# Staging of the input activations in a two-layer S5/HGRN2/GLA block kernel, with the slot budgets of its on-chip pools

A Trainium2 kernel in Tile, reviewed for correctness before it was run.

## The reference

~~~python
import math
import jax, jax.numpy as jnp
from jax import lax
import numpy as np
D_MODEL = 1024
BATCH = 1
SEQ = 512
DEPTH = 2
MIX_WIDTH = D_MODEL
S5_WIDTH = MIX_WIDTH // 2
S5_GROUP_DIM = 16
S5_GROUPS = S5_WIDTH // S5_GROUP_DIM
S5_STATE = 64
S5_DT_MIN = 1e-3
S5_DT_MAX = 1e-1
HG_WIDTH = MIX_WIDTH - S5_WIDTH
HG_HEADS = 4
HG_HEAD_DIM = HG_WIDTH // HG_HEADS
GLA_HEADS = 4
GLA_KEY_WIDTH = D_MODEL // 2
GLA_VALUE_WIDTH = D_MODEL
GLA_DK = GLA_KEY_WIDTH // GLA_HEADS
GLA_DV = GLA_VALUE_WIDTH // GLA_HEADS
GLA_GATE_RANK = 16
GLA_GATE_NORM = 16.0
CHUNK = 64
FFN_HIDDEN = -(-8 * D_MODEL // (3 * 256)) * 256
N_EVEN = (DEPTH + 1) // 2
N_ODD = DEPTH // 2
EVEN_IN = S5_WIDTH + 4 * HG_WIDTH
ODD_IN = 2 * GLA_KEY_WIDTH + 2 * GLA_VALUE_WIDTH
N_MOD = 6
EPS = 1e-6
kernel_name = "hybrid_s5_hgrn2_gla_adaln_block"
def rms_norm(x, g):
    xf = x.astype(jnp.float32)
    y = xf * lax.rsqrt(jnp.mean(xf * xf, axis=-1, keepdims=True) + EPS)
    return (y * g.astype(jnp.float32)).astype(x.dtype)
def modulate(h, shift, scale):
    return h * (1 + scale[:, None, :]) + shift[:, None, :]
def _linear_recurrence_combine(e_i, e_j):
    a_i, b_i = e_i
    a_j, b_j = e_j
    return a_j * a_i, a_j * b_i + b_j
def chunk_gated_linear(q, k, v, log_g):
    bsz, seq, heads, dk = q.shape
    dv = v.shape[-1]
    n_chunks = seq // CHUNK
    def to_chunks(t):
        t = t.astype(jnp.float32).reshape(bsz, n_chunks, CHUNK, heads, t.shape[-1])
        return t.transpose(1, 0, 3, 2, 4)
    causal = jnp.tril(jnp.ones((CHUNK, CHUNK), dtype=bool))
    def step(state, inp):
        qc, kc, vc, gc = inp
        cum = jnp.cumsum(gc, axis=2)
        o_inter = jnp.einsum('bhik,bhkv->bhiv', qc * jnp.exp(cum), state)
        diff = cum[:, :, :, None, :] - cum[:, :, None, :, :]
        decay = jnp.exp(jnp.where(causal[:, :, None], diff, -jnp.inf))
        scores = jnp.einsum('bhik,bhjk,bhijk->bhij', qc, kc, decay)
        o_intra = jnp.einsum('bhij,bhjv->bhiv', scores, vc)
        last = cum[:, :, -1:, :]
        new_state = (jnp.exp(last[:, :, 0, :])[..., None] * state
                     + jnp.einsum('bhjk,bhjv->bhkv', kc * jnp.exp(last - cum), vc))
        return new_state, o_inter + o_intra
    state0 = jnp.zeros((bsz, heads, dk, dv), jnp.float32)
    _, o = lax.scan(step, state0, (to_chunks(q), to_chunks(k), to_chunks(v), to_chunks(log_g)))
    return o.transpose(1, 0, 3, 2, 4).reshape(bsz, seq, heads, dv)
def s5_mixer(u, lam_re, lam_im, b_re, b_im, c_re, c_im, d_skip, log_step, w_glu, b_glu):
    f32 = jnp.float32
    bsz, seq, _ = u.shape
    uf = u.astype(f32).reshape(bsz, seq, S5_GROUPS, S5_GROUP_DIM)
    lam = lax.complex(lam_re.astype(f32), lam_im.astype(f32))
    delta = jnp.exp(log_step.astype(f32))[:, None]
    lam_bar = jnp.exp(lam * delta)
    b_mat = lax.complex(b_re.astype(f32), b_im.astype(f32))
    b_bar = ((lam_bar - 1.0) / lam)[:, :, None] * b_mat
    bu = jnp.einsum('gph,blgh->blgp', b_bar, uf)
    a = jnp.broadcast_to(lam_bar, (1, seq, S5_GROUPS, S5_STATE))
    _, states = lax.associative_scan(_linear_recurrence_combine, (a, bu), axis=1)
    c_mat = lax.complex(c_re.astype(f32), c_im.astype(f32))
    y = (jnp.einsum('ghp,blgp->blgh', c_mat, states).real
         + d_skip.astype(f32).reshape(S5_GROUPS, S5_GROUP_DIM) * uf)
    y = jax.nn.gelu(y.reshape(bsz, seq, S5_WIDTH))
    return y * jax.nn.sigmoid(y @ w_glu.astype(f32) + b_glu.astype(f32))
def hgrn2_mixer(q_raw, f_raw, i_raw, g_raw, lower_bound, norm_g):
    f32 = jnp.float32
    bsz, seq, _ = q_raw.shape
    shp = (bsz, seq, HG_HEADS, HG_HEAD_DIM)
    f_pre = f_raw.astype(f32)
    lb = lower_bound.astype(f32)
    forget = lb + (1 - lb) * jax.nn.sigmoid(f_pre)
    key = (1 - lb) * jax.nn.sigmoid(-f_pre)
    query = jax.nn.silu(q_raw.astype(f32))
    o = chunk_gated_linear(query.reshape(shp), key.reshape(shp), i_raw.reshape(shp),
                           jnp.log(forget).reshape(shp))
    o = rms_norm(o, norm_g) * jax.nn.silu(g_raw.astype(f32).reshape(shp))
    return o.reshape(bsz, seq, HG_WIDTH)
def gla_mixer(h, w_in, w_a1, w_a2, b_a, norm_g):
    f32 = jnp.float32
    bsz, seq, _ = h.shape
    kshp = (bsz, seq, GLA_HEADS, GLA_DK)
    vshp = (bsz, seq, GLA_HEADS, GLA_DV)
    z = h @ w_in
    q, k, v, r = jnp.split(z, [GLA_KEY_WIDTH, 2 * GLA_KEY_WIDTH, 2 * GLA_KEY_WIDTH + GLA_VALUE_WIDTH], axis=-1)
    log_a = jax.nn.log_sigmoid(((h @ w_a1) @ w_a2 + b_a).astype(f32)) / GLA_GATE_NORM
    o = chunk_gated_linear(q.astype(f32).reshape(kshp) * (GLA_DK ** -0.5), k.reshape(kshp),
                           v.reshape(vshp), log_a.reshape(kshp))
    o = rms_norm(o, norm_g) * jax.nn.silu(r.astype(f32).reshape(vshp))
    return o.reshape(bsz, seq, GLA_VALUE_WIDTH)
def swiglu(h, w1, w3, w2):
    return (jax.nn.silu(h @ w1) * (h @ w3)) @ w2
def setup_inputs(seed: int = 0) -> dict:
    key = jax.random.key(seed)
    keys = list(jax.random.split(key, 32))
    def nrm(shape, scale):
        return scale * jax.random.normal(keys.pop(), shape, jnp.float32)
    D = D_MODEL
    inp = {}
    inp['x'] = nrm((BATCH, SEQ, D), 1.0)
    inp['c'] = nrm((BATCH, D), 1.0)
    inp['ada_w'] = nrm((DEPTH, D, N_MOD * D), 0.5 * D ** -0.5)
    inp['ada_b'] = nrm((DEPTH, N_MOD * D), 0.02)
    inp['norm_mix_g'] = 1.0 + nrm((DEPTH, D), 0.02)
    inp['norm_ffn_g'] = 1.0 + nrm((DEPTH, D), 0.02)
    inp['ev_w_in'] = nrm((N_EVEN, D, EVEN_IN), D ** -0.5)
    inp['ev_w_out'] = nrm((N_EVEN, MIX_WIDTH, D), MIX_WIDTH ** -0.5)
    inp['s5_lam_re'] = -0.5 * (1.0 + nrm((N_EVEN, S5_GROUPS, S5_STATE), 0.01))
    n_idx = jnp.arange(S5_STATE, dtype=jnp.float32)
    inp['s5_lam_im'] = math.pi * n_idx * (1.0 + nrm((N_EVEN, S5_GROUPS, S5_STATE), 0.01))
    inp['s5_b_re'] = nrm((N_EVEN, S5_GROUPS, S5_STATE, S5_GROUP_DIM), (2 * S5_GROUP_DIM) ** -0.5)
    inp['s5_b_im'] = nrm((N_EVEN, S5_GROUPS, S5_STATE, S5_GROUP_DIM), (2 * S5_GROUP_DIM) ** -0.5)
    inp['s5_c_re'] = nrm((N_EVEN, S5_GROUPS, S5_GROUP_DIM, S5_STATE), S5_STATE ** -0.5)
    inp['s5_c_im'] = nrm((N_EVEN, S5_GROUPS, S5_GROUP_DIM, S5_STATE), S5_STATE ** -0.5)
    inp['s5_d'] = nrm((N_EVEN, S5_WIDTH), 1.0)
    inp['s5_log_step'] = jax.random.uniform(keys.pop(), (N_EVEN, S5_GROUPS), jnp.float32,
                                            minval=math.log(S5_DT_MIN), maxval=math.log(S5_DT_MAX))
    inp['s5_w_glu'] = nrm((N_EVEN, S5_WIDTH, S5_WIDTH), S5_WIDTH ** -0.5)
    inp['s5_b_glu'] = nrm((N_EVEN, S5_WIDTH), 0.02)
    inp['hg_lb_logits'] = nrm((DEPTH + 1, HG_WIDTH), 0.1)
    inp['hg_norm_g'] = 1.0 + nrm((N_EVEN, HG_HEAD_DIM), 0.02)
    inp['od_w_in'] = nrm((N_ODD, D, ODD_IN), D ** -0.5)
    inp['od_w_a1'] = nrm((N_ODD, D, GLA_GATE_RANK), D ** -0.5)
    inp['od_w_a2'] = nrm((N_ODD, GLA_GATE_RANK, GLA_KEY_WIDTH), GLA_GATE_RANK ** -0.5)
    inp['od_b_a'] = nrm((N_ODD, GLA_KEY_WIDTH), 0.02)
    inp['gla_norm_g'] = 1.0 + nrm((N_ODD, GLA_DV), 0.02)
    inp['od_w_out'] = nrm((N_ODD, GLA_VALUE_WIDTH, D), GLA_VALUE_WIDTH ** -0.5)
    inp['ffn_w1'] = nrm((DEPTH, D, FFN_HIDDEN), D ** -0.5)
    inp['ffn_w3'] = nrm((DEPTH, D, FFN_HIDDEN), D ** -0.5)
    inp['ffn_w2'] = nrm((DEPTH, FFN_HIDDEN, D), FFN_HIDDEN ** -0.5)
    inp['final_norm_g'] = 1.0 + nrm((D,), 0.02)
    return inp
def reference(x, c, ada_w, ada_b, norm_mix_g, norm_ffn_g, ev_w_in, ev_w_out,
              s5_lam_re, s5_lam_im, s5_b_re, s5_b_im, s5_c_re, s5_c_im, s5_d, s5_log_step,
              s5_w_glu, s5_b_glu, hg_lb_logits, hg_norm_g, od_w_in, od_w_a1, od_w_a2, od_b_a,
              gla_norm_g, od_w_out, ffn_w1, ffn_w3, ffn_w2, final_norm_g):
    lower_bounds = jnp.cumsum(jax.nn.softmax(hg_lb_logits.astype(jnp.float32), axis=0), axis=0)
    cond = jax.nn.silu(c)
    for layer in range(DEPTH):
        mod = cond @ ada_w[layer] + ada_b[layer]
        shift_m, scale_m, gate_m, shift_f, scale_f, gate_f = jnp.split(mod, N_MOD, axis=-1)
        h = modulate(rms_norm(x, norm_mix_g[layer]), shift_m, scale_m)
        if layer % 2 == 0:
            e = layer // 2
            z = h @ ev_w_in[e]
            u, hq, hf, hi, hg = jnp.split(
                z, [S5_WIDTH, S5_WIDTH + HG_WIDTH, S5_WIDTH + 2 * HG_WIDTH, S5_WIDTH + 3 * HG_WIDTH], axis=-1)
            y_a = s5_mixer(u, s5_lam_re[e], s5_lam_im[e], s5_b_re[e], s5_b_im[e], s5_c_re[e],
                           s5_c_im[e], s5_d[e], s5_log_step[e], s5_w_glu[e], s5_b_glu[e])
            y_b = hgrn2_mixer(hq, hf, hi, hg, lower_bounds[layer], hg_norm_g[e])
            mixed = jnp.concatenate([y_a, y_b], axis=-1).astype(x.dtype) @ ev_w_out[e]
        else:
            o = layer // 2
            y_c = gla_mixer(h, od_w_in[o], od_w_a1[o], od_w_a2[o], od_b_a[o], gla_norm_g[o])
            mixed = y_c.astype(x.dtype) @ od_w_out[o]
        x = x + gate_m[:, None, :] * mixed
        h = modulate(rms_norm(x, norm_ffn_g[layer]), shift_f, scale_f)
        x = x + gate_f[:, None, :] * swiglu(h, ffn_w1[layer], ffn_w3[layer], ffn_w2[layer])
    return rms_norm(x, final_norm_g)
_drawn_inputs = setup_inputs
def setup_inputs(seed=0):
    import zlib
    import numpy as np
    out = dict(_drawn_inputs(seed))
    spreads = {}
    factors = {'norm_mix_g': 5.869,
     'norm_ffn_g': 7.446,
     's5_lam_re': 64.0,
     's5_lam_im': 56.664,
     's5_b_re': 64.0,
     's5_b_im': 64.0,
     's5_c_re': 64.0,
     's5_c_im': 64.0,
     's5_log_step': 62.232,
     's5_b_glu': 64.0,
     'hg_lb_logits': 8.0,
     'hg_norm_g': 8.0,
     'od_b_a': 26.493,
     'gla_norm_g': 34.858,
     'final_norm_g': 7.843}
    for name, (base, spread) in spreads.items():
        noise = np.random.default_rng([zlib.crc32(name.encode()), seed]).standard_normal(out[name].shape)
        drawn = base * np.exp(spread * noise) if base else spread * noise
        out[name] = __import__('jax').numpy.asarray(drawn.astype(out[name].dtype))
    for name, factor in factors.items():
        out[name] = (out[name] * factor).astype(out[name].dtype)
    return out
~~~

## The kernel before

This version deadlocked:

~~~text
DeadlockException: Deadlock detected!
Tile xps4_162 (needed by I-163, InstMatmult from kernel.py::141) is waiting for a slot of tag 'mm' of pool 'pm' (bufs=4); all of that tag's slots are held by xps0_138, xps1_144, xps2_150, xps3_156.
Tile xtok3_92 (needed by I-93, InstDMACopy from kernel.py::82) is waiting for a slot of tag 'ar' of pool 'ap' (bufs=3); all of that tag's slots are held by xtok0_86, xtok1_88, xtok2_90.
Tile whi_u3_1066 (needed by I-1067, InstActivation from kernel.py::61) is waiting for a slot of tag 'whi' of pool 'wp' (bufs=3); all of that tag's slots are held by whi_u0_484, whi_u1_678, whi_u2_872.
Tile raw_hg0_1434 (needed by I-1435, InstDMACopy from kernel.py::145) is waiting for a slot of tag 'raw' of pool 'wp' (bufs=4); all of that tag's slots are held by raw_hf0_1258, raw_hq0_1295, raw_hv0_1329, raw_u3_1064.
If the tiles on a line above must be live at the same time, raise bufs= for their tag or give some of them another tag.
  line 766, in kernel: with tile.TileContext(nc) as tc:
~~~

~~~python
import math
from contextlib import ExitStack
import concourse.bass as bass
import concourse.tile as tile
from concourse import mybir
from concourse._compat import with_exitstack
F32 = mybir.dt.float32
F32R = mybir.dt.float32r
U32 = mybir.dt.uint32
AF = mybir.ActivationFunctionType
ALU = mybir.AluOpType
AX = mybir.AxisListType
P = 128
D = 1024
T = 512
KT = D // P
NB = T // P
HID = 2816
S5W = 512
EPS = 1e-6
LEVELS = (64, 32, 16, 8, 4, 2, 1)
MAGIC = 12582912.0
TWO_PI = 6.2831850051879883
PI2_A = 6.28125
PI2_B = 0.0019350051879882812
PI2_C = 3.0199e-07
@with_exitstack
def trunk(
    ctx: ExitStack,
    tc: tile.TileContext,
    x, c, ada_w, ada_b, norm_mix_g, norm_ffn_g, ev_w_in, ev_w_out,
    s5_lam_re, s5_lam_im, s5_b_re, s5_b_im, s5_c_re, s5_c_im, s5_d, s5_log_step,
    s5_w_glu, s5_b_glu, hg_lb_logits, hg_norm_g, od_w_in, od_w_a1, od_w_a2, od_b_a,
    gla_norm_g, od_w_out, ffn_w1, ffn_w3, ffn_w2, final_norm_g,
    cst, lmask, out,
):
    nc = tc.nc
    x = x[0]
    out = out[0]
    cp = ctx.enter_context(tc.tile_pool(name="cp", bufs=1))
    wp = ctx.enter_context(tc.tile_pool(name="wp", bufs=3))
    xp = ctx.enter_context(tc.tile_pool(name="xp", bufs=1))
    hp = ctx.enter_context(tc.tile_pool(name="hp", bufs=2))
    tp = ctx.enter_context(tc.tile_pool(name="tp", bufs=35))
    ap = ctx.enter_context(tc.tile_pool(name="ap", bufs=2))
    sp = ctx.enter_context(tc.tile_pool(name="sp", bufs=4))
    pm = ctx.enter_context(tc.tile_pool(name="pm", bufs=4, space=bass.MemoryType.PSUM))
    pa = ctx.enter_context(tc.tile_pool(name="pa", bufs=4, space=bass.MemoryType.PSUM))
    def tt(name, shape=(P, T), dtype=F32):
        return tp.tile(list(shape), dtype, tag="t", name=name)
    def sm(name, shape, dtype=F32, bufs=4):
        return sp.tile(list(shape), dtype, name=name, tag=name, bufs=bufs)
    def const(name, shape, dtype=F32):
        return cp.tile(list(shape), dtype, name=name, tag=name)
    def mm_ps(name, shape=(P, T)):
        return pm.tile(list(shape), F32, tag="mm", name=name)
    def ax_ps(name, shape=(P, T)):
        return pa.tile(list(shape), F32, tag="ax", name=name)
    V, A, G, PE = nc.vector, nc.scalar, nc.gpsimd, nc.tensor
    def act(o, i, f, **kw):
        A.activation(out=o, in_=i, func=f, **kw)
    def ttv(e, o, a, b, op):
        e.tensor_tensor(out=o, in0=a, in1=b, op=op)
    def tsv(e, o, a, s1, op0, s2=None, op1=None):
        if s2 is None:
            e.tensor_scalar(out=o, in0=a, scalar1=s1, scalar2=None, op0=op0)
        else:
            e.tensor_scalar(out=o, in0=a, scalar1=s1, scalar2=s2, op0=op0, op1=op1)
    def stt(o, a, s, b, op0, op1):
        V.scalar_tensor_tensor(out=o, in0=a, scalar=s, in1=b, op0=op0, op1=op1)
    cs = const("cs", [P, 260])
    nc.sync.dma_start(out=cs, in_=cst)
    ident = cs[:, 0:P]
    cidx = cs[:, P : 2 * P]
    mhalf = [cs[:, 256:257], cs[:, 257:258]]
    mpar = [cs[:, 258:259], cs[:, 259:260]]
    rows2 = const("rows2", [32, P])
    nc.sync.dma_start(out=rows2[0:8, :], in_=c.rearrange("o (k p) -> (o k) p", p=P))
    xtok = []
    for b in range(NB):
        xb = ap.tile([P, D], F32, tag="ar", name=f"xtok{b}", bufs=3)
        nc.sync.dma_start(out=xb, in_=x[b * P : (b + 1) * P, :])
        xtok.append(xb)
    rows1 = const("rows1", [P, P])
    nc.sync.dma_start(out=rows1[0:96, :], in_=ada_b.rearrange("l (k p) -> (l k) p", p=P))
    nc.sync.dma_start(out=rows1[96:112, :], in_=norm_mix_g.rearrange("l (k p) -> (l k) p", p=P))
    nc.sync.dma_start(out=rows1[112:128, :], in_=norm_ffn_g.rearrange("l (k p) -> (l k) p", p=P))
    nc.scalar.dma_start(out=rows2[12:16, :], in_=s5_b_glu.rearrange("o (k p) -> (o k) p", p=P))
    nc.scalar.dma_start(out=rows2[16:28, :], in_=hg_lb_logits.rearrange("o (k p) -> (o k) p", p=P))
    nc.scalar.dma_start(out=rows2[28:32, :], in_=od_b_a.rearrange("o (k p) -> (o k) p", p=P))
    nc.scalar.dma_start(out=rows2[8:12, :], in_=s5_d.rearrange("o (k p) -> (o k) p", p=P))
    prow = const("prow", [16, 4, P])
    nc.scalar.dma_start(out=prow[:, 0, :], in_=s5_lam_re[0].rearrange("(j g) p -> j (g p)", g=2))
    nc.scalar.dma_start(out=prow[:, 1, :], in_=s5_lam_im[0].rearrange("(j g) p -> j (g p)", g=2))
    lsrow = const("lsrow", [16, 2])
    nc.scalar.dma_start(out=lsrow, in_=s5_log_step[0].rearrange("(j g) -> j g", g=2))
    drow = const("drow", [16, 32])
    nc.scalar.dma_start(out=drow, in_=s5_d[0].rearrange("(j c) -> j c", c=32))
    ones = const("ones", [P, P])
    G.memset(ones, 1.0)
    rmask = const("rmask", [P, T])
    G.memset(rmask, 1.0)
    G.memset(rmask[:, 0:T:P], 0.0)
    epsc = const("epsc", [P, 1])
    G.memset(epsc, EPS)
    hpic = const("hpic", [P, 1])
    G.memset(hpic, math.pi / 2)
    cols1 = const("cols1", [P, P])
    cols2 = const("cols2", [P, 32])
    cond = const("cond", [P, KT])
    mod = const("mod", [P, 2, 48])
    gsc = const("gsc", [P, 4, KT])
    tps = ax_ps("tps")
    PE.transpose(tps[:, 0:32], rows2, ident[0:32, 0:32])
    V.tensor_copy(out=cols2, in_=tps[:, 0:32])
    act(cond, cols2[:, 0:8], AF.Silu)
    tps = ax_ps("tps")
    PE.transpose(tps[:, 0:P], rows1, ident)
    V.tensor_copy(out=cols1, in_=tps[:, 0:P])
    def ada(l, i):
        acc = ap.tile([P, D], F32, tag="acc", name=f"acc{l}{i}", bufs=2)
        for k in range(KT):
            wr = ap.tile([P, D], F32, tag="ar", name=f"ar{l}{i}{k}", bufs=3)
            nc.sync.dma_start(out=wr, in_=ada_w[l, k * P : (k + 1) * P, i * D : (i + 1) * D])
            if k == 0:
                tsv(V, acc, wr, cond[:, 0:1], ALU.mult)
            else:
                stt(acc, wr, cond[:, k : k + 1], acc, ALU.mult, ALU.add)
        fp = ax_ps(f"fold{l}{i}")
        for m in range(KT):
            PE.matmul(fp[:, m : m + 1], lhsT=acc[:, m * P : (m + 1) * P], rhs=ones[:, 0:1], start=True, stop=True)
        ttv(V, mod[:, l, i * 8 : i * 8 + 8], fp[:, 0:8], cols1[:, l * 48 + i * 8 : l * 48 + i * 8 + 8], ALU.add)
        if i in (1, 4):
            q = l * 2 + i // 4
            g = cols1[:, 96 + (i // 4) * 16 + l * 8 : 96 + (i // 4) * 16 + l * 8 + 8]
            stt(gsc[:, q, :], mod[:, l, i * 8 : i * 8 + 8], 1.0, g, ALU.add, ALU.mult)
    xT = [xp.tile([P, T], F32, name=f"x{m}", tag=f"x{m}") for m in range(KT)]
    for m in range(KT):
        ps = mm_ps(f"xps{m}")
        for b in range(NB):
            PE.transpose(ps[:, b * P : (b + 1) * P], xtok[b][:, m * P : (m + 1) * P], ident)
        act(xT[m], ps, AF.Copy)
    def wload(src, nk, name):
        raw = wp.tile([P, nk, P], F32, tag="raw", name=f"raw_{name}", bufs=4)
        nc.sync.dma_start(out=raw, in_=src.rearrange("(k p) n -> p k n", p=P))
        hi = wp.tile([P, nk, P], F32R, tag="whi", name=f"whi_{name}", bufs=3)
        act(hi, raw, AF.Copy)
        lo = wp.tile([P, nk, P], F32R, tag="wlo", name=f"wlo_{name}", bufs=3)
        ttv(V, lo, raw, hi.bitcast(F32), ALU.subtract)
        return hi, lo
    def split(e, src, name):
        hi = tt(f"hi_{name}", dtype=F32R)
        lo = tt(f"lo_{name}", dtype=F32R)
        act(hi, src, AF.Copy)
        ttv(e, lo, src, hi.bitcast(F32), ALU.subtract)
        return hi, lo
    def proj(ps, parts, acts):
        n = sum(p[2] for p in parts)
        i = 0
        for hi, lo, nk in parts:
            for k in range(nk):
                ah, al = acts[i]
                PE.matmul(ps, lhsT=hi[:, k, :], rhs=ah, start=(i == 0), stop=False)
                PE.matmul(ps, lhsT=hi[:, k, :], rhs=al, start=False, stop=False)
                i += 1
                PE.matmul(ps, lhsT=lo[:, k, :], rhs=ah, start=False, stop=(i == n))
    def proj_tok(ps, hi, lo, acts):
        for b in range(NB):
            o = ps[:, b, :]
            s = slice(b * P, (b + 1) * P)
            for k in range(KT):
                ah, al = acts[k]
                PE.matmul(o, lhsT=ah[:, s], rhs=hi[:, k, :], start=(k == 0), stop=False)
                PE.matmul(o, lhsT=ah[:, s], rhs=lo[:, k, :], start=False, stop=False)
                PE.matmul(o, lhsT=al[:, s], rhs=hi[:, k, :], start=False, stop=(k == KT - 1))
    def norm_mod(q, l, base, name):
        acc = tt(f"na_{name}")
        act(acc, xT[0], AF.Square)
        last = None
        for m in range(1, KT):
            sq = tt(f"nsq_{name}{m}")
            act(sq, xT[m], AF.Square)
            if m < KT - 1:
                ttv(G, acc, acc, sq, ALU.add)
            else:
                last = sq
        st = ax_ps(f"nst_{name}")
        for b in range(NB):
            s = slice(b * P, (b + 1) * P)
            PE.matmul(st[:, b : b + 1], lhsT=acc[:, s], rhs=ones[:, 0:1], start=True, stop=False)
            PE.matmul(st[:, b : b + 1], lhsT=last[:, s], rhs=ones[:, 0:1], start=False, stop=True)
        rs = sm("nrs", [P, NB])
        act(rs, st[:, 0:NB], AF.Sqrt, scale=1.0 / D, bias=epsc)
        V.reciprocal(out=rs, in_=rs)
        dg = tt(f"ndg_{name}", (P, NB, P))
        for b in range(NB):
            tsv(V, dg[:, b, :], ident, rs[:, b : b + 1], ALU.mult)
        rb = ax_ps(f"nrb_{name}", (P, NB, P))
        for b in range(NB):
            PE.matmul(rb[:, b, :], lhsT=ones, rhs=dg[:, b, :], start=True, stop=True)
        rb = rb.rearrange("p b t -> p (b t)")
        hh = hp.tile([P, KT, T], F32R, tag="h", name=f"hhi_{name}", bufs=2)
        hl = hp.tile([P, KT, T], F32R, tag="h", name=f"hlo_{name}", bufs=2)
        res = []
        for m in range(KT):
            hf = tt(f"hf_{name}{m}")
            ttv(V, hf, xT[m], rb, ALU.mult)
            act(hf, hf, AF.Identity, scale=gsc[:, q, m : m + 1], bias=mod[:, l, base + m : base + m + 1])
            act(hh[:, m, :], hf, AF.Copy)
            ttv(G if m % 2 else V, hl[:, m, :], hf, hh[:, m, :].bitcast(F32), ALU.subtract)
            res.append((hh[:, m, :], hl[:, m, :]))
        return res
    def residual(ps, m, gate):
        stt(xT[m], ps, gate, xT[m], ALU.mult, ALU.add)
    msk = const("msk", [P, len(LEVELS) * 64], U32)
    nc.scalar.dma_start(out=msk, in_=lmask)
    def core(name, Q, K, lg, vw, dv):
        cum = tt(f"cum_{name}")
        V.tensor_tensor_scan(out=cum, data0=rmask, data1=lg, initial=0.0, op0=ALU.mult, op1=ALU.add)
        sc = tt(f"sc_{name}", (P, NB, P))
        ps = ax_ps(f"dgp_{name}", (P, NB, P))
        for w in range(NB):
            s = slice(w * P, (w + 1) * P)
            PE.matmul(ps[:, w, :], lhsT=K[:, s], rhs=Q[:, s], start=True, stop=True)
        ttv(V, sc, ps, ident.unsqueeze(1).to_broadcast([P, NB, P]), ALU.mult)
        for li, b in enumerate(LEVELS):
            n = T // (2 * b)
            X = tt(f"X_{name}{b}")
            xv = X.rearrange("p (n b) -> p n b", b=2 * b)
            cv = cum.rearrange("p (n b) -> p n b", b=2 * b)
            qv = Q.rearrange("p (n b) -> p n b", b=2 * b)
            kv = K.rearrange("p (n b) -> p n b", b=2 * b)
            ref = cv[:, :, b - 1 : b].to_broadcast([P, n, b])
            ttv(G, xv[:, :, b:], cv[:, :, b:], ref, ALU.subtract)
            ttv(G, xv[:, :, :b], ref, cv[:, :, :b], ALU.subtract)
            act(X, X, AF.Exp)
            ttv(V, xv[:, :, b:], xv[:, :, b:], qv[:, :, b:], ALU.mult)
            ttv(V, xv[:, :, :b], xv[:, :, :b], kv[:, :, :b], ALU.mult)
            ps = ax_ps(f"lv_{name}{b}", (P, NB, 64))
            nb = 64 // b
            for w in range(NB):
                PE.matmul(
                    ps[:, w, :].rearrange("p (n b) -> p n b", b=b),
                    lhsT=X[:, w * P : (w + 1) * P],
                    rhs=xv[:, w * nb : (w + 1) * nb, b:], start=True, stop=True,
                )
            V.copy_predicated(
                out=sc.rearrange("p w (n b) -> p (w n) b", b=2 * b)[:, :, b:],
                mask=msk[:, li * 64 : (li + 1) * 64].unsqueeze(1).to_broadcast([P, NB, 64])
                .rearrange("p w (n b) -> p w n b", b=b),
                data=ps.rearrange("p w (n b) -> p (w n) b", b=b),
            )
        e0 = tt(f"e0_{name}")
        act(e0, cum, AF.Exp)
        el = sm("el", [P, NB])
        V.tensor_copy(out=el, in_=e0[:, P - 1 : T : P])
        ttv(G, e0, e0, Q, ALU.mult)
        kh = tt(f"kh_{name}", (P, 3, P))
        c3 = cum[:, 0 : 3 * P].rearrange("p (w t) -> p w t", t=P)
        ttv(G, kh, c3[:, :, P - 1 : P].to_broadcast([P, 3, P]), c3, ALU.subtract)
        act(kh, kh, AF.Exp)
        ttv(G, kh, kh, K[:, 0 : 3 * P].rearrange("p (w t) -> p w t", t=P), ALU.mult)
        ps = ax_ps(f"kht_{name}", (P, 3, P))
        for w in range(3):
            PE.transpose(ps[:, w, :], kh[:, w, :], ident)
        kt = tt(f"kT_{name}", (P, 3, P))
        act(kt, ps, AF.Copy)
        st = [None]
        for w in range(3):
            ps = ax_ps(f"st_{name}{w}", (P, dv))
            PE.matmul(ps, lhsT=kt[:, w, :], rhs=vw(w), start=True, stop=True)
            S = sm(f"S{dv}", [P, dv], bufs=4)
            if w == 0:
                V.tensor_copy(out=S, in_=ps)
            else:
                stt(S, st[w], el[:, w : w + 1], ps, ALU.mult, ALU.add)
            st.append(S)
        wp_ = T // dv
        os = []
        for w0 in range(0, NB, wp_):
            po = ax_ps(f"o_{name}{w0}", (P, wp_, dv))
            for w in range(w0, w0 + wp_):
                o = po[:, w - w0, :]
                PE.matmul(o, lhsT=sc[:, w, :], rhs=vw(w), start=True, stop=(w == 0))
                if w:
                    PE.matmul(o, lhsT=e0[:, w * P : (w + 1) * P], rhs=st[w], start=False, stop=True)
            os.append((po, range(w0, w0 + wp_)))
        return os
    def head_out(name, os, gate, dv):
        ss = sm("ss", [P, NB])
        junk = tt(f"jk_{name}", (P, T))
        for po, ws in os:
            for i, w in enumerate(ws):
                act(junk[:, 0:dv], po[:, i, :], AF.Square, accum_out=ss[:, w : w + 1])
        rs = sm("hrs", [P, NB])
        act(rs, ss, AF.Ln, scale=1.0 / dv, bias=epsc)
        act(rs, rs, AF.Exp, scale=-0.5)
        ys = []
        for po, ws in os:
            y = tt(f"y_{name}{ws[0]}", (P, len(ws), dv))
            for i, w in enumerate(ws):
                stt(y[:, i, :], po[:, i, :], rs[:, w : w + 1], gate(w), ALU.mult, ALU.mult)
            for i, w in enumerate(ws):
                ys.append(y[:, i, :])
        res = []
        for v in range(dv // P):
            ps = ax_ps(f"yT_{name}{v}")
            for w in range(NB):
                PE.transpose(ps[:, w * P : (w + 1) * P], ys[w][:, v * P : (v + 1) * P], ident)
            res.append(split(V, ps, f"y_{name}{v}"))
        return res
    def s5_params():
        A_, B_ = prow[:, 2, :], prow[:, 3, :]
        act(lsrow, lsrow, AF.Exp)
        db = lsrow.unsqueeze(2).to_broadcast([16, 2, 64])
        for i in range(2):
            ttv(G, prow[:, 2 + i, :].rearrange("j (g p) -> j g p", g=2),
                prow[:, i, :].rearrange("j (g p) -> j g p", g=2), db, ALU.mult)
        ps = ax_ps("pps")
        for i in range(4):
            PE.transpose(ps[:, i * 16 : (i + 1) * 16], prow[:, i, :], ident[0:16, 0:16])
        PE.transpose(ps[0:32, 64:80], drow, ident[0:16, 0:16])
        pc = const("pc", [P, 80])
        V.tensor_copy(out=pc[:, 0:64], in_=ps[:, 0:64])
        V.tensor_copy(out=pc[0:32, 64:80], in_=ps[0:32, 64:80])
        lr, li, a, b = (pc[:, i * 16 : (i + 1) * 16] for i in range(4))
        s = const("s5s", [P, 24, 16])
        n, r, sh, ch, sb, cm, ea, p, em, m, e1r, e1i, t0, t1, den, cr, ci, fr, rho, fh, fl = (s[:, i, :] for i in range(21))
        tsv(G, n, b, 1.0 / (2 * math.pi), ALU.mult, MAGIC, ALU.add)
        tsv(G, n, n, MAGIC, ALU.subtract)
        tsv(G, t0, n, PI2_A, ALU.mult)
        ttv(G, r, b, t0, ALU.subtract)
        tsv(G, t0, n, PI2_B, ALU.mult)
        ttv(G, r, r, t0, ALU.subtract)
        tsv(G, t0, n, PI2_C, ALU.mult)
        ttv(G, r, r, t0, ALU.subtract)
        act(sh, r, AF.Sin, scale=0.5)
        act(t1, r, AF.Abs)
        act(ch, t1, AF.Sin, scale=-0.5, bias=hpic)
        act(ea, a, AF.Exp)
        act(rho, a, AF.Exp, scale=4.0)
        ttv(G, sb, sh, ch, ALU.mult)
        tsv(G, sb, sb, 2.0, ALU.mult)
        ttv(G, cm, sh, sh, ALU.mult)
        tsv(G, cm, cm, -2.0, ALU.mult)
        tsv(V, p, a, 1.0 / 40320, ALU.mult)
        for f in (5040, 720, 120, 24, 6, 2, 1):
            stt(p, p, 1.0 / f, a, ALU.add, ALU.mult)
        tsv(V, em, ea, -1.0, ALU.add)
        mk = const("s5mk", [P, 16], U32)
        act(t0, a, AF.Abs)
        tsv(V, mk, t0, 0.35, ALU.is_lt)
        V.copy_predicated(out=em, mask=mk, data=p)
        tsv(V, t0, cm, 1.0, ALU.add)
        ttv(V, t0, t0, em, ALU.mult)
        ttv(V, e1r, t0, cm, ALU.add)
        ttv(V, e1i, ea, sb, ALU.mult)
        ttv(V, t0, lr, lr, ALU.mult)
        ttv(V, t1, li, li, ALU.mult)
        ttv(V, den, t0, t1, ALU.add)
        V.reciprocal(out=den, in_=den)
        ttv(V, t0, e1r, lr, ALU.mult)
        ttv(V, t1, e1i, li, ALU.mult)
        ttv(V, t0, t0, t1, ALU.add)
        ttv(V, cr, t0, den, ALU.mult)
        ttv(V, t0, e1i, lr, ALU.mult)
        ttv(V, t1, e1r, li, ALU.mult)
        ttv(V, t0, t0, t1, ALU.subtract)
        ttv(V, ci, t0, den, ALU.mult)
        L = const("s5L", [P, 2, 16, 5])
        G.memset(L[:, 0, :, 0], 1.0)
        G.memset(L[:, 1, :, 0], 0.0)
        tsv(V, L[:, 0, :, 1], e1r, 1.0, ALU.add)
        V.tensor_copy(out=L[:, 1, :, 1], in_=e1i)
        for k in range(2, 5):
            i, j = k // 2, k - k // 2
            ttv(V, t0, L[:, 0, :, i], L[:, 0, :, j], ALU.mult)
            ttv(V, t1, L[:, 1, :, i], L[:, 1, :, j], ALU.mult)
            ttv(V, L[:, 0, :, k], t0, t1, ALU.subtract)
            ttv(V, t0, L[:, 0, :, i], L[:, 1, :, j], ALU.mult)
            ttv(V, t1, L[:, 1, :, i], L[:, 0, :, j], ALU.mult)
            ttv(V, L[:, 1, :, k], t0, t1, ALU.add)
        tsv(V, fr, r, 4.0 / (2 * math.pi), ALU.mult)
        tsv(V, t0, fr, MAGIC, ALU.add, MAGIC, ALU.subtract)
        ttv(V, fr, fr, t0, ALU.subtract)
        fr_r = const("s5fr", [P, 16], F32R)
        V.tensor_copy(out=fr_r, in_=fr)
        V.tensor_copy(out=fh, in_=fr_r.bitcast(F32))
        ttv(V, fl, fr, fh, ALU.subtract)
        bn = [tt(f"bn{i}", (P, 16, 16)) for i in range(2)]
        nc.scalar.dma_start(out=bn[0], in_=s5_b_re[0].rearrange("(j g) p h -> (g p) j h", g=2))
        nc.scalar.dma_start(out=bn[1], in_=s5_b_im[0].rearrange("(j g) p h -> (g p) j h", g=2))
        crb, cib = (z.unsqueeze(2).to_broadcast([P, 16, 16]) for z in (cr, ci))
        bb = []
        for i in range(2):
            u = tt(f"bu{i}", (P, 16, 16))
            v = tt(f"bv{i}", (P, 16, 16))
            ttv(G, u, bn[i], crb, ALU.mult)
            ttv(G, v, bn[1 - i], cib, ALU.mult)
            ttv(G, u, u, v, ALU.add if i else ALU.subtract)
            o = tt(f"bb{i}", (P, 16, 2, 16))
            for g in range(2):
                tsv(G, o[:, :, g, :], u, mhalf[g], ALU.mult)
            bb.append(o.rearrange("p j g h -> p j (g h)"))
        cm_ = []
        for i, src in enumerate((s5_c_re, s5_c_im)):
            cn = tt(f"cn{i}", (P, 4, 64))
            nc.scalar.dma_start(out=cn, in_=src[0].rearrange("(q g) h p -> (g h) q p", g=8))
            o = tt(f"cm{i}", (P, 4, 2, 64))
            for g in range(2):
                tsv(G, o[:, :, g, :], cn, mpar[g], ALU.mult)
            cm_.append(o.rearrange("p q g s -> p q (g s)"))
        return L, bb, cm_, rho, fh, fl, pc
    def s5_block(q, uT, prm):
        L, bb, cm_, rho, fh, fl, pc = prm
        js = slice(q * 4, q * 4 + 4)
        ps = ax_ps(f"cps{q}", (P, 2, P))
        for i in range(2):
            PE.transpose(ps[:, i, :], cm_[i][:, q, :], ident)
        Cb = tt(f"Cb{q}", (P, 2, 4, 32))
        V.tensor_copy(out=Cb[:, 0].rearrange("p j c -> p (j c)"), in_=ps[:, 0, :])
        tsv(V, Cb[:, 1].rearrange("p j c -> p (j c)"), ps[:, 1, :], -1.0, ALU.mult)
        def cmul(e, xr, xi, k0, sgn, name):
            sh = [P, 4, 4, 32]
            xr, xi = (z.unsqueeze(2).to_broadcast(sh) for z in (xr, xi))
            lr, li = (L[:, z, js, k0 : k0 + 4].unsqueeze(3).to_broadcast(sh) for z in (0, 1))
            t = [tt(f"{name}{q}{z}", (P, 4, 4, 32)) for z in "abcd"]
            ttv(e, t[0], xr, lr, ALU.mult)
            ttv(e, t[1], xi, li, ALU.mult)
            ttv(e, t[0], t[0], t[1], ALU.add if sgn else ALU.subtract)
            ttv(e, t[2], xi, lr, ALU.mult)
            ttv(e, t[3], xr, li, ALU.mult)
            ttv(e, t[2], t[2], t[3], ALU.subtract if sgn else ALU.add)
            return t[0].rearrange("p j k c -> p j (k c)"), t[2].rearrange("p j k c -> p j (k c)")
        Br, Bi = cmul(G, bb[0][:, js, :], bb[1][:, js, :], 0, False, "B")
        Wr, Wi = cmul(G, Cb[:, 0], Cb[:, 1], 1, True, "W")
        mp = ax_ps(f"M{q}", (P, 4, 32))
        for j in range(4):
            PE.matmul(mp[:, j, :], lhsT=Br[:, j, :], rhs=Cb[:, 0, j, :], start=True, stop=False)
            PE.matmul(mp[:, j, :], lhsT=Bi[:, j, :], rhs=Cb[:, 1, j, :], start=False, stop=True)
        Km = tt(f"K{q}", (P, 4, 4, 32))
        G.memset(Km, 0.0)
        dk = tt(f"dk{q}", (P, 4, 32))
        ttv(V, dk[0:32], ident[0:32, 0:32].unsqueeze(1).to_broadcast([32, 4, 32]),
            pc[0:32, 64 + q * 4 : 68 + q * 4].unsqueeze(2).to_broadcast([32, 4, 32]), ALU.mult)
        ttv(V, dk[0:32], mp[0:32], dk[0:32], ALU.add)
        for k in range(4):
            for s in range(4 - k):
                r = 3 - s
                src = dk[0:32] if k == 0 else mp[32 * k : 32 * k + 32]
                V.tensor_copy(out=Km[32 * r : 32 * r + 32, :, s + k, :], in_=src)
        Wn = []
        for i, B in enumerate((Br, Bi)):
            ps = ax_ps(f"wnp{q}{i}", (P, 4, P))
            for j in range(4):
                PE.transpose(ps[:, j, :], B[:, j, :], ident)
            w = tt(f"wn{q}{i}", (P, 4, P))
            act(w, ps, AF.Copy)
            Wn.append(w)
        shp = [P, 4, P]
        cb = cidx.unsqueeze(1).to_broadcast(shp)
        ph = tt(f"ph{q}", shp)
        rn = tt(f"rn{q}", shp)
        ttv(G, ph, fh[:, js].unsqueeze(2).to_broadcast(shp), cb, ALU.mult)
        tsv(G, rn, ph, MAGIC, ALU.add)
        tsv(G, rn, rn, MAGIC, ALU.subtract)
        ttv(G, ph, ph, rn, ALU.subtract)
        ttv(G, rn, fl[:, js].unsqueeze(2).to_broadcast(shp), cb, ALU.mult)
        ttv(G, ph, ph, rn, ALU.add)
        tsv(G, ph, ph, 0.5, ALU.min, -0.5, ALU.max)
        cosT = tt(f"cos{q}", shp)
        sinT = tt(f"sin{q}", shp)
        act(cosT, ph, AF.Abs)
        act(cosT, cosT, AF.Sin, scale=-TWO_PI, bias=hpic)
        act(sinT, ph, AF.Sin, scale=TWO_PI)
        U = tt(f"U{q}", (P, 4, P))
        for j in range(4):
            for s in range(4):
                r = 3 - s
                V.tensor_copy(out=U[32 * r : 32 * r + 32, j, :], in_=uT[32 * j : 32 * j + 32, s:T:4])
        vps = []
        for i in range(2):
            ps = ax_ps(f"vps{q}{i}", (P, 4, P))
            for j in range(4):
                PE.matmul(ps[:, j, :], lhsT=Wn[i][:, j, :], rhs=U[:, j, :], start=True, stop=True)
            vps.append(ps)
        t = [tt(f"rz{q}{z}", shp) for z in "abcd"]
        ttv(V, t[0], vps[0], cosT, ALU.mult)
        ttv(V, t[1], vps[1], sinT, ALU.mult)
        ttv(V, t[2], vps[1], cosT, ALU.mult)
        ttv(V, t[3], vps[0], sinT, ALU.mult)
        ttv(G, t[0], t[0], t[1], ALU.add)
        ttv(G, t[2], t[2], t[3], ALU.subtract)
        z = [t[1], t[3]]
        for i in range(2):
            for j in range(4):
                V.tensor_tensor_scan(
                    out=z[i][:, j, :], data0=rho[:, q * 4 + j : q * 4 + j + 1].to_broadcast([P, P]),
                    data1=t[2 * i][:, j, :], initial=0.0, op0=ALU.mult, op1=ALU.add)
        X = [tt(f"Xs{q}{i}", shp) for i in range(2)]
        e = t[0], t[2]
        ttv(G, e[0], z[0], cosT, ALU.mult)
        ttv(G, e[1], z[1], sinT, ALU.mult)
        ttv(V, X[0][:, :, 1:], e[0][:, :, 0 : P - 1], e[1][:, :, 0 : P - 1], ALU.subtract)
        ttv(G, z[0], z[0], sinT, ALU.mult)
        ttv(G, z[1], z[1], cosT, ALU.mult)
        ttv(V, X[1][:, :, 1:], z[0][:, :, 0 : P - 1], z[1][:, :, 0 : P - 1], ALU.add)
        for i in range(2):
            G.memset(X[i][:, :, 0:1], 0.0)
        yp = ax_ps(f"yp{q}", (P, 4, P))
        for j in range(4):
            PE.matmul(yp[:, j, :], lhsT=Km[:, j].rearrange("p t c -> p (t c)"), rhs=U[:, j, :], start=True, stop=False)
            PE.matmul(yp[:, j, :], lhsT=Wr[:, j, :], rhs=X[0][:, j, :], start=False, stop=False)
            PE.matmul(yp[:, j, :], lhsT=Wi[:, j, :], rhs=X[1][:, j, :], start=False, stop=True)
        yf = tt(f"yf{q}")
        for j in range(4):
            for s in range(4):
                act(yf[32 * j : 32 * j + 32, s:T:4], yp[32 * s : 32 * s + 32, j, :], AF.Gelu_apprx_tanh)
        return yf
    def s5_glu(yf):
        wg = []
        for k in range(4):
            w = tt(f"wg{k}")
            nc.sync.dma_start(out=w, in_=s5_w_glu[0, k * P : (k + 1) * P, :])
            wg.append(w)
        res = []
        for m in range(4):
            ps = mm_ps(f"glu{m}")
            for k in range(4):
                PE.matmul(ps, lhsT=wg[k][:, m * P : (m + 1) * P], rhs=yf[k], start=(k == 0), stop=(k == 3))
            y = tt(f"ys{m}")
            act(y, ps, AF.Sigmoid, bias=cols2[:, 12 + m : 13 + m])
            ttv(G, y, y, yf[m], ALU.mult)
            res.append(split(V, y, f"ys{m}"))
        return res
    def ffn(l, h, last):
        w1, w3, w2 = ffn_w1[l], ffn_w3[l], ffn_w2[l]
        nh = HID // P
        t0 = 0
        for part, n in enumerate((12, 10)):
            gs = []
            for t in range(t0, t0 + n):
                cs_ = slice(t * P, (t + 1) * P)
                hi, lo = wload(w1[:, cs_], KT, f"a{l}{t}")
                pa_ = mm_ps(f"f1_{l}{t}")
                proj(pa_, [(hi, lo, KT)], h)
                hi, lo = wload(w3[:, cs_], KT, f"b{l}{t}")
                pb_ = mm_ps(f"f3_{l}{t}")
                proj(pb_, [(hi, lo, KT)], h)
                g = tt(f"g{l}{t}")
                act(g, pa_, AF.Silu)
                ttv(V, g, g, pb_, ALU.mult)
                gs.append(split(V, g, f"g{l}{t}"))
            for m in range(KT):
                cs_ = slice(m * P, (m + 1) * P)
                parts = []
                hn = n // 2
                for i in range(2):
                    r0 = (t0 + i * hn) * P
                    hi, lo = wload(w2[r0 : r0 + hn * P, cs_], hn, f"c{l}{part}{m}{i}")
                    parts.append((hi, lo, hn))
                ps = mm_ps(f"f2_{l}{part}{m}")
                proj(ps, parts, gs)
                residual(ps, m, mod[:, l, 40 + m : 41 + m])
                if last and part == 1:
                    finish(m)
            t0 += n
    ada(0, 1)
    ada(0, 0)
    prm = s5_params()
    h = norm_mod(0, 0, 0, "m0")
    lbm = const("lbm", [P, 12, 4])
    lg_ = [cols2[:, 16 + 4 * i : 20 + 4 * i] for i in range(3)]
    z = [lbm[:, i, :] for i in range(8)]
    ttv(V, z[0], lg_[0], lg_[1], ALU.max)
    ttv(V, z[0], z[0], lg_[2], ALU.max)
    for i in range(3):
        ttv(V, z[1 + i], lg_[i], z[0], ALU.subtract)
        act(z[1 + i], z[1 + i], AF.Exp)
    ttv(V, z[4], z[1], z[2], ALU.add)
    ttv(V, z[4], z[4], z[3], ALU.add)
    V.reciprocal(out=z[4], in_=z[4])
    ttv(V, z[5], z[1], z[4], ALU.mult)
    tsv(V, z[6], z[5], -1.0, ALU.mult, 1.0, ALU.add)
    lb, oml = z[5], z[6]
    hng = const("hng", [P, P])
    nc.scalar.dma_start(out=hng, in_=hg_norm_g.partition_broadcast(P).rearrange("p o n -> p (o n)"))
    gng = const("gng", [P, 2 * P])
    nc.scalar.dma_start(out=gng, in_=gla_norm_g.partition_broadcast(P).rearrange("p o n -> p (o n)"))
    win = ev_w_in[0]
    yfs = []
    for q in range(4):
        hi, lo = wload(win[:, q * P : (q + 1) * P], KT, f"u{q}")
        ps = mm_ps(f"u{q}")
        proj(ps, [(hi, lo, KT)], h)
        yfs.append(s5_block(q, ps, prm))
    heads = []
    for hd in range(4):
        c0 = S5W + 512 + hd * P
        hi, lo = wload(win[:, c0 : c0 + P], KT, f"hf{hd}")
        ps = mm_ps(f"hf{hd}")
        proj(ps, [(hi, lo, KT)], h)
        lg = tt(f"lg{hd}")
        K = tt(f"hk{hd}")
        act(lg, ps, AF.Sigmoid)
        act(K, ps, AF.Sigmoid, scale=-1.0)
        tsv(G, K, K, oml[:, hd : hd + 1], ALU.mult)
        act(lg, lg, AF.Ln, scale=oml[:, hd : hd + 1], bias=lb[:, hd : hd + 1])
        c0 = S5W + hd * P
        hi, lo = wload(win[:, c0 : c0 + P], KT, f"hq{hd}")
        ps = mm_ps(f"hq{hd}")
        proj(ps, [(hi, lo, KT)], h)
        Q = tt(f"hq{hd}")
        act(Q, ps, AF.Sigmoid)
        ttv(V, Q, Q, ps, ALU.mult)
        c0 = S5W + 2 * 512 + hd * P
        hi, lo = wload(win[:, c0 : c0 + P], KT, f"hv{hd}")
        ps = mm_ps(f"hv{hd}", (P, NB, P))
        proj_tok(ps, hi, lo, h)
        vt = tt(f"hv{hd}", (P, NB, P))
        act(vt, ps, AF.Copy)
        c0 = S5W + 3 * 512 + hd * P
        hi, lo = wload(win[:, c0 : c0 + P], KT, f"hg{hd}")
        ps = mm_ps(f"hg{hd}", (P, NB, P))
        proj_tok(ps, hi, lo, h)
        gt = tt(f"hg{hd}", (P, NB, P))
        act(gt, ps, AF.Sigmoid)
        ttv(V, gt, gt, ps, ALU.mult)
        ttv(G, gt, gt, hng.unsqueeze(1).to_broadcast([P, NB, P]), ALU.mult)
        os = core(f"h{hd}", Q, K, lg, lambda w, vt=vt: vt[:, w, :], P)
        heads += head_out(f"h{hd}", os, lambda w, gt=gt: gt[:, w, :], P)
    ada(0, 2)
    ada(0, 4)
    ada(0, 3)
    ys = s5_glu(yfs) + heads
    def out_proj(w, ys, l):
        for m in range(KT):
            hi, lo = wload(w[:, m * P : (m + 1) * P], KT, f"o{l}{m}")
            ps = mm_ps(f"op{l}{m}")
            proj(ps, [(hi, lo, KT)], ys)
            residual(ps, m, mod[:, l, 16 + m : 17 + m])
    out_proj(ev_w_out[0], ys, 0)
    h = norm_mod(1, 0, 24, "f0")
    ada(0, 5)
    ffn(0, h, False)
    for i in (1, 0, 2, 4, 3, 5):
        ada(1, i)
    h = norm_mod(2, 1, 0, "m1")
    win = od_w_in[0]
    a1 = const("a1", [P, KT, 16])
    nc.scalar.dma_start(out=a1, in_=od_w_a1[0].rearrange("(k p) n -> p k n", p=P))
    a1h = const("a1h", [P, KT, 16], F32R)
    a1l = const("a1l", [P, KT, 16], F32R)
    act(a1h, a1, AF.Copy)
    ttv(V, a1l, a1, a1h.bitcast(F32), ALU.subtract)
    a2 = const("a2", [16, 512])
    nc.scalar.dma_start(out=a2, in_=od_w_a2[0])
    ps = mm_ps("ga1")
    proj(ps[0:16, :], [(a1h, a1l, KT)], h)
    ga = tt("ga")
    V.tensor_copy(out=ga[0:16, :], in_=ps[0:16, :])
    heads = []
    for hd in range(4):
        ps = mm_ps(f"ga2{hd}")
        PE.matmul(ps, lhsT=a2[:, hd * P : (hd + 1) * P], rhs=ga[0:16, :], start=True, stop=True)
        zt = tt(f"gz{hd}")
        lg = tt(f"glg{hd}")
        bcol = cols2[:, 28 + hd : 29 + hd]
        act(lg, ps, AF.Abs, bias=bcol)
        tsv(V, zt, ps, bcol, ALU.add, 0.0, ALU.min)
        act(lg, lg, AF.Exp, scale=-1.0)
        act(lg, lg, AF.Ln, bias=1.0)
        ttv(G, lg, zt, lg, ALU.subtract)
        tsv(G, lg, lg, 1.0 / 16.0, ALU.mult)
        hi, lo = wload(win[:, hd * P : (hd + 1) * P], KT, f"gq{hd}")
        ps = mm_ps(f"gq{hd}")
        proj(ps, [(hi, lo, KT)], h)
        Q = tt(f"gq{hd}")
        act(Q, ps, AF.Copy, scale=P ** -0.5)
        hi, lo = wload(win[:, 512 + hd * P : 512 + (hd + 1) * P], KT, f"gk{hd}")
        ps = mm_ps(f"gk{hd}")
        proj(ps, [(hi, lo, KT)], h)
        K = tt(f"gk{hd}")
        act(K, ps, AF.Copy)
        vt = [tt(f"gv{hd}{i}", (P, 2, 2 * P)) for i in range(2)]
        gt = [tt(f"gr{hd}{i}", (P, 2, 2 * P)) for i in range(2)]
        for v in range(2):
            c0 = 1024 + hd * 256 + v * P
            hi, lo = wload(win[:, c0 : c0 + P], KT, f"gv{hd}{v}")
            ps = mm_ps(f"gv{hd}{v}", (P, NB, P))
            proj_tok(ps, hi, lo, h)
            for i in range(2):
                act(vt[i][:, :, v * P : (v + 1) * P], ps[:, 2 * i : 2 * i + 2, :], AF.Copy)
        for v in range(2):
            c0 = 2048 + hd * 256 + v * P
            hi, lo = wload(win[:, c0 : c0 + P], KT, f"gr{hd}{v}")
            ps = mm_ps(f"gr{hd}{v}", (P, NB, P))
            proj_tok(ps, hi, lo, h)
            for i in range(2):
                act(gt[i][:, :, v * P : (v + 1) * P], ps[:, 2 * i : 2 * i + 2, :], AF.Silu)
        for i in range(2):
            ttv(G, gt[i], gt[i], gng.unsqueeze(1).to_broadcast([P, 2, 2 * P]), ALU.mult)
        os = core(f"g{hd}", Q, K, lg, lambda w, vt=vt: vt[w // 2][:, w % 2, :], 2 * P)
        heads += head_out(f"g{hd}", os, lambda w, gt=gt: gt[w // 2][:, w % 2, :], 2 * P)
    out_proj(od_w_out[0], heads, 1)
    h = norm_mod(3, 1, 24, "f1")
    fg = const("fg", [P, D])
    nc.scalar.dma_start(out=fg, in_=final_norm_g.partition_broadcast(P))
    fss = const("fss", [P, KT, NB])
    fin = {}
    def finish(m):
        if "x" not in fin:
            fin["x"] = hp.tile([P, NB, D], F32, tag="h", name="xfin", bufs=2)
        ps = ax_ps(f"fin{m}", (P, NB, P))
        for b in range(NB):
            PE.transpose(ps[:, b, :], xT[m][:, b * P : (b + 1) * P], ident)
        sq = tt(f"fsq{m}", (P, NB, P))
        act(sq, ps, AF.Square)
        ttv(V, fin["x"][:, :, m * P : (m + 1) * P], ps,
            fg[:, m * P : (m + 1) * P].unsqueeze(1).to_broadcast([P, NB, P]), ALU.mult)
        V.tensor_reduce(out=fss[:, m, :], in_=sq, op=ALU.add, axis=AX.X)
    ffn(1, h, True)
    ss = sm("fs", [P, NB])
    V.tensor_reduce(out=ss, in_=fss.rearrange("p m b -> p b m"), op=ALU.add, axis=AX.X)
    rs = sm("frs", [P, NB])
    act(rs, ss, AF.Sqrt, scale=1.0 / D, bias=epsc)
    V.reciprocal(out=rs, in_=rs)
    for b in range(NB):
        xb = fin["x"][:, b, :]
        ob = ap.tile([P, D], F32, tag="ar", name=f"ob{b}", bufs=3)
        if b % 2:
            act(ob, xb, AF.Copy, scale=rs[:, b : b + 1])
        else:
            tsv(V, ob, xb, rs[:, b : b + 1], ALU.mult)
        nc.sync.dma_start(out=out[b * P : (b + 1) * P, :], in_=ob)
_INS = ['x', 'c', 'ada_w', 'ada_b', 'norm_mix_g', 'norm_ffn_g', 'ev_w_in', 'ev_w_out',
        's5_lam_re', 's5_lam_im', 's5_b_re', 's5_b_im', 's5_c_re', 's5_c_im', 's5_d', 's5_log_step',
        's5_w_glu', 's5_b_glu', 'hg_lb_logits', 'hg_norm_g', 'od_w_in', 'od_w_a1', 'od_w_a2', 'od_b_a',
        'gla_norm_g', 'od_w_out', 'ffn_w1', 'ffn_w3', 'ffn_w2', 'final_norm_g']
def _constants():
    import numpy as np
    p = np.arange(P)
    cst = np.zeros((P, 260), np.float32)
    cst[:, 0:P] = np.eye(P)
    cst[:, P : 2 * P] = p[None, :]
    cst[:, 256] = p < 64
    cst[:, 257] = p >= 64
    cst[:, 258] = (p // 16) % 2 == 0
    cst[:, 259] = (p // 16) % 2 == 1
    cols = np.arange(64)
    lm = [((p[:, None] // (2 * b) == cols[None, :] // b) & (p[:, None] % (2 * b) < b)) for b in LEVELS]
    return cst, np.concatenate(lm, axis=1).astype(np.uint32)
def kernel(**inputs):
    import numpy as np
    import concourse.bacc as bacc
    from concourse.bass_utils import run_bass_kernel_spmd
    nc = bacc.Bacc("TRN2", target_bir_lowering=False, num_devices=1)
    arrays, args = {}, []
    named = [(n, np.ascontiguousarray(inputs[n])) for n in _INS]
    cst, lm = _constants()
    named += [("cst", cst), ("lmask", lm)]
    for name, a in named:
        arrays[f"in_{name}_dram"] = a
        args.append(nc.dram_tensor(f"in_{name}_dram", a.shape, mybir.dt.from_np(a.dtype), kind="ExternalInput").ap())
    args.append(nc.dram_tensor("out_dram", (1, T, D), F32, kind="ExternalOutput").ap())
    with tile.TileContext(nc) as tc:
        trunk(tc, *args)
    r = run_bass_kernel_spmd(nc, [arrays], core_ids=[0])
    return r.results[0]["out_dram"]
~~~

## The change

The kernel runs the whole two-layer trunk with activations held feature-major in `xT`, and uses hi/lo F32R splits to keep near-fp32 matmul precision. The change loads the four token blocks of `x` into one `[P, NB, D]` tile, `xin`, which borrows a slot of the 16 KiB tag `h`. The four blocks can then be live together while they are transposed into `xT`. Tag `ar` is left to the streamed `ada_w` tiles and the output staging, and no SBUF is added.

~~~diff
--- before.py
+++ after.py
@@ -75,13 +75,12 @@
     mhalf = [cs[:, 256:257], cs[:, 257:258]]
     mpar = [cs[:, 258:259], cs[:, 259:260]]
     rows2 = const("rows2", [32, P])
     nc.sync.dma_start(out=rows2[0:8, :], in_=c.rearrange("o (k p) -> (o k) p", p=P))
-    xtok = []
+    xin = hp.tile([P, NB, D], F32, tag="h", name="xin", bufs=2)
+    xtok = [xin[:, b, :] for b in range(NB)]
     for b in range(NB):
-        xb = ap.tile([P, D], F32, tag="ar", name=f"xtok{b}", bufs=3)
-        nc.sync.dma_start(out=xb, in_=x[b * P : (b + 1) * P, :])
-        xtok.append(xb)
+        nc.sync.dma_start(out=xtok[b], in_=x[b * P : (b + 1) * P, :])
     rows1 = const("rows1", [P, P])
     nc.sync.dma_start(out=rows1[0:96, :], in_=ada_b.rearrange("l (k p) -> (l k) p", p=P))
     nc.sync.dma_start(out=rows1[96:112, :], in_=norm_mix_g.rearrange("l (k p) -> (l k) p", p=P))
     nc.sync.dma_start(out=rows1[112:128, :], in_=norm_ffn_g.rearrange("l (k p) -> (l k) p", p=P))
~~~

## The check

The check is the build for the chip, then a run in the instruction-level simulator with its race detector on. The run must end, and the outputs must be finite and agree with the reference within bounds. The ways it can end:

A. it passes
B. a data race: two accesses to the same memory (SBUF, PSUM or DRAM) that nothing orders, a PSUM bank conflict among them
C. a semaphore race: a wait that different increments can meet, or an increment or clear that is not ordered with a wait and can change what the wait sees
D. deadlock or hang: instructions wait on each other for ever, whether the build finds the cycle, the simulator stops, or the run times out
E. NaN or inf turns up in an output or on the way
F. wrong values: finite, but they differ from the reference by more than the check allows
G. a read of memory that was never written or still holds another tile's data, or an access out of bounds
H. the build refuses the kernel: no space, an operand or instruction that the hardware rules do not allow, or a check of the builder such as low-precision accumulation
I. the chip stops the program with an error

## The review, before the run

**The earlier deadlock.** Each `xps{m}` reads all four token blocks, but tag `ar` has three slots. `xtok3` could never land, `xps0..3` filled `mm`, and the `whi` and `raw` waits followed. Now `xin` is one tile with four DMAs into disjoint slices. `xtok[b]` is a view of it, so the transposes depend on those DMAs.

**Tag `h`, 2 slots.** First writes come in this order: `xin`, the hi/lo pairs of m0, f0, m1 and f1, then `xfin`.
- The last reader of `xin` is the `xps7` transpose group, written before `norm_mod(0, 0, 0, "m0")`.
- Each pair is last read by the projections before the next `norm_mod`.
- `xfin` is first written in `finish(0)`, after the last `proj(..., h)` of part 1.

The live count never exceeds 2.

**Other tags.** Slots of a tag are given in written order. The earliest unissued instruction therefore blocks only if its tag is overfull in program order.
- Tag `t`, 35 slots:
  - `s5_block` at q=3 holds 4 parameter tiles, 3 `yf`, `Wr/Wi`, `Km`, `U`, cos/sin, four `rz` and two `Xs`, which is 19.
  - `s5_glu` holds 8 head tiles, 4 `wg`, 4 `yf`, 8 results and a temporary, about 25.
  - `ffn` with n=12 holds 22 + 3 = 25.
  - The last GLA head holds 12 + 6 + 5 = 23.
- `mm`, 4 slots: two in `ffn`, otherwise one or two.
- `ax`, 4 slots: two `vps`, or two `po` plus one transpose target.
- `raw` 4, `whi`/`wlo` 3: at most two weight tiles are live, in the `w2` pair.
- `S128`/`S256`, 4 slots: three states live. `ar` and `acc`: streaming only.

**Space.** `tp` 70, `wp` 40, `xp` 16, `hp` 32 and `ap` 20 KiB, plus about 21.5 for `cp` and 6.75 for `sp`, give about 206.3 KiB. The Trainium skill's SBUF page puts the usable space near 208 KiB. Eight PSUM banks are used exactly. The change adds nothing to either.

**PSUM.** Several groups share a bank in `nst`, `proj_tok`, `po` and `yp`, but each finishes before the next `start=True`. The Trainium skill's PSUM page says `first_mm` clears bits, not data, so finished columns survive. Pairs such as `act(lg, ps, AF.Abs...)` and `tsv(V, zt, ps...)` read one bank from two engines; the scheduler serializes a bank within a tensor. No GpSimd operand is in PSUM, and no Vector operation has two PSUM inputs.

**Uninitialised reads.** All 32 rows of `rows2`, all of `rows1`, `xin`, `U`, `yf`, `xfin` and `fss` are covered. `pc` beyond partition 31 in columns 64:80, `dk` beyond 31 and `ga` beyond 15 are never read. `sc` is filled by the diagonal product before `copy_predicated`.

**Numerics.** The scaled `s5_log_step` lies in about −430..−143, so delta underflows to 0. Then `a=b=0`, `rho=1`, the B terms are 0 and only the D skip remains, as in the reference. `den` stays large. Sin arguments lie within ±3.1415925. Every exponent in `core` is at most 0 up to rounding, and the state is carried from window to window, so the 128-token windows match the reference's 64-token chunks. Column offsets of `ev_w_in` and `od_w_in`, the head order into `out_proj`, and the gate columns 16 and 40 all check. `proj` and `proj_tok` include both cross terms.

**Least trusted place.** `V.copy_predicated` in `core` gets a `[P, NB, nb, b]` mask beside a `[P, NB*nb, b]` output and data. Counts and element order agree, and the earlier build traced it. That build stopped in scheduling, though, so its execution is unproven. The same holds for later legality checks and for the F32R rounding that the hi/lo split relies on.

Chances: A 0.73, B 0.02, C 0.01, D 0.06, E 0.02, F 0.06, G 0.03, H 0.06, I 0.01.

Forecast: A

## The result

The version passed the check.

## Why

**The old cycle.** In code order `xtok0`, `xtok1` and `xtok2` take the three slots of tag `ar`, `xtok3` comes fourth, and the `xps` loop follows. The report shows `xtok3_92` waiting for a slot held by the first three. Those are free only when `xps7`, the last reader, has transposed them.

Every `xps{m}` also reads `xtok[3]`, so `xps0` to `xps3` could not finish and be evacuated. They held all four `mm` slots that `xps4_162` waited for, so `xps7` was never reached. The `whi` and `raw` lines are later work whose projections need `h`, which needs `xT`.

**What removes it.** `xin = hp.tile([P, NB, D], F32, tag="h", name="xin", bufs=2)` holds all four blocks in one slot, and `xtok = [xin[:, b, :] for b in range(NB)]` are views. The four loads write disjoint slices, and each transpose depends on the load it reads. No reader of an `ar` tile now waits for a later `ar` tile. The earlier failure and this pass differ only in these lines, so they decide this point.

**Reuse of tag `h`.** First writes run `xin`, `hhi`/`hlo` for m0, f0, m1 and f1, then `xfin`.
- `hhi_m0` can take the second slot at once. `hlo_m0` needs the slot of `xin`, whose last read is in `xps7`. `norm_mod` reads all of `xT`, so that read is already behind it.
- `xfin` is first written in `finish(0)`, after the last `proj(..., h)` of the second FFN part.

A read of `xtok` placed after `hlo_m0`, or a call to `finish` while `h` was still needed, could close a new cycle, if the reads still owed waited in turn on the tile that needs the slot (not run).

**Space.** The review counts about 206.3 of roughly 208 KiB. Following the report's hint with a fourth `ar` slot adds 4 KiB, about 210.3, which by this count does not fit (not run). Borrowing an idle 16 KiB slot adds no SBUF.

**Remaining slots.** The `t` peaks counted are 25 of 35. `mm`, `ax`, `raw`, `whi` and `wlo` each have a slot to spare or more. The finished build bears the counts out as sufficient, though not as exact.

**The scores in `core`.** `sc` is fully written by the diagonal product before `V.copy_predicated` fills in the seven levels, and the mask selects only earlier keys of the same 2b block. Dropping a level would leave pairs at zero. Each exponent is at most 0 up to rounding, because the log decays are at most 0 and `cum` therefore does not rise within a window, which `rmask` restarts at every 128 tokens. The pass shows that the differently grouped mask and output views are accepted and give agreeing values.

**What the evidence does not settle.** With these inputs delta underflows to 0, so the S5 B terms vanish. The skip path through `Km`, `U` and `yf` is exercised, but a finite error in `Wr`, `Wi`, `cosT` or `rho` would be multiplied by zero, and the S5 scan is given zeros alone. Agreement says little about that recurrence at other step sizes. The size of the numerical margin is also not shown.

## On a chip

The Trainium skill's page "ScalarE: Activation LUTs" reports exp off by up to 165 ULP and a loose budget for sqrt, and this kernel uses Exp, Ln, Sin, Sqrt and Gelu. Whether the chip rounds an F32R copy as the hi/lo split expects is supported by nothing shown.

## The review in hindsight

The forecast was right. The deciding step was to list the first writes of tag `h` as `xin`, four pairs and `xfin`, and to give the last reader of `xin` and of each pair. With the paragraph on the earlier deadlock, that showed that the cycle was gone and that the borrowed slot made no new one. The counts for the other tags and for space then closed the next likely failures.

The place named as least trusted, `V.copy_predicated`, proved sound in the simulator.

There is one real gap. Under numerics the review found that delta underflows and that "only the D skip remains, as in the reference", and took this as reassurance. The same fact means that the check cannot see most finite errors in the S5 recurrence, and the review did not say so.

## What to carry to other kernels

When a deadlock report names a tag whose holders are all read by one consumer, count how many tiles that consumer needs at once and compare it with `bufs`. Lines in the report about later tags may only be consequences.

A fix that borrows a slot of another tag needs the whole order of that tag's first writes and last reads, up to the last tile of the kernel. Add up SBUF before raising `bufs` instead.

Check also whether the test inputs drive a path to zero, because a pass then says little about that path.
